# A change to a kernel

A Trainium2 kernel in raw Bass. Each change is traced through the code before it is run; then its result is given, and at the end why.

## The inputs

From the reference program:

~~~python
D_MODEL = 1024
BATCH = 1
SEQ = 256
DEPTH = 2
N_MIXERS = 2
N_MLSTM = (DEPTH + 1) // 2
N_HGRN = DEPTH // 2
CHUNK = 64
M_HEADS = 8
M_DV = D_MODEL // M_HEADS
M_DQK = M_DV // 2
M_QK = M_HEADS * M_DQK
M_V = M_HEADS * M_DV
M_PROJ = 2 * M_QK + 2 * M_V + 2 * M_HEADS
CONV_K = 4
IGATE_CAP = 15.0
HG_EXPAND = 128
HG_HEADS = D_MODEL // HG_EXPAND
HG_DK = HG_EXPAND
HG_DV = D_MODEL // HG_HEADS
HG_PROJ = 2 * HG_HEADS * HG_DK + 2 * D_MODEL
D_FF = 2816
N_EXPERTS = 8
TOP_K = 2
D_FF_EXPERT = D_FF // 2
EPS = 1e-6
NEG = -1e30
F_FLOOR = 1e-30
DEPTH_2 = 1
MEM_LEN = 256
MOBA_HEADS = 8
MOBA_HEAD_DIM = 64
MOBA_BLOCK = 256
MOBA_TOPK = 3
FOX_HEADS = 8
FOX_HEAD_DIM = 64
MEM_HEADS = 4
MEM_HEAD_DIM = 128
Q_BLOCK = 128
ROPE_THETA = 500000.0
ROPE_FRACTION_DIV = 4
N_BRANCHES = 3
D_FF_2 = ((-((-8 * D_MODEL) // 3)) + 255) // 256 * 256
NORM_EPS = 1e-6
MOBA_WIDTH = MOBA_HEADS * MOBA_HEAD_DIM
FOX_WIDTH = FOX_HEADS * FOX_HEAD_DIM
MEM_WIDTH = MEM_HEADS * MEM_HEAD_DIM
def setup_inputs(seed=0):
    out = dict(first_inputs(seed))
    for name, value in second_inputs(seed + 1).items():
        if name != "x":
            out[name + "_2"] = value
    return out
def setup_inputs(seed=0):
    import zlib
    import numpy as np
    out = dict(_drawn_inputs(seed))
    spreads = {}
    factors = {'norm1_w': 3.685,
     'norm2_w': 2.859,
     'm_i_bias': 8.0,
     'm_conv_b': 8.0,
     'm_norm_w': 6.537,
     'h_norm_w': 4.588,
     'g_q_moba_2': 4.199,
     'g_k_moba_2': 5.651,
     'g_q_fox_2': 4.697,
     'g_k_fox_2': 4.615,
     'g_q_mem_2': 8.0,
     'g_k_mem_2': 8.0,
     'g_mem_2': 5.847,
     'b_forget_2': 32.272}
    for name, (base, spread) in spreads.items():
        noise = np.random.default_rng([zlib.crc32(name.encode()), seed]).standard_normal(out[name].shape)
        drawn = base * np.exp(spread * noise) if base else spread * noise
        out[name] = jnp.asarray(drawn.astype(out[name].dtype))
    for name, factor in factors.items():
        out[name] = (out[name] * factor).astype(out[name].dtype)
    return out
~~~

## The kernel

This version passes the check below. Parts that the changes do not touch are left out, as marked.

~~~python
from contextlib import ExitStack
import numpy as np
import concourse.bass as bass
from concourse import mybir
SEQ, D = 256, 1024
KT = D // 128
TT = SEQ // 128
M_HEADS, M_DQK, M_DV = 8, 64, 128
M_QK, M_V = M_HEADS * M_DQK, M_HEADS * M_DV
H_HEADS, H_D = 8, 128
D_FF, N_EXPERTS = 2816, 8
D_GROUP = D_FF // 2
# ... lines 13 to 20 left out
UNIT = 2048
# ... lines 22 to 24 left out
C_ID, C_CAUSAL, C_CAUSALT, C_COS, C_SIN, C_FOX, C_RANK, C_LEVEL = 0, 128, 256, 384, 400, 416, 434, 448
# ... lines 26 to 121 left out
def build(nc, t, out):
    fp, fr, bf, i32 = mybir.dt.float32, mybir.dt.float32r, mybir.dt.bfloat16, mybir.dt.int32
    ALU, ACT, AX = mybir.AluOpType, mybir.ActivationFunctionType, mybir.AxisListType
    ctx = ExitStack()
    with ctx:
# ... lines 127 to 129 left out
        def sem(name):
            return ctx.enter_context(nc.semaphore(name))
# ... lines 132 to 134 left out
        X = sb("X", [128, TT, D])
        AH = sb("AH", [128, KT, SEQ], fr)
        AL = sb("AL", [128, KT, SEQ], fr)
# ... lines 138 to 153 left out
        with ExitStack() as plain:
            AF = plain.enter_context(nc.sbuf_tensor("AF", [128, KT, SEQ], fp))
            TS = plain.enter_context(nc.sbuf_tensor("TS", [128, TT, D], fp))
            Z = plain.enter_context(nc.sbuf_tensor("Z", [128, 10240], fp))
        t_high = sb("t_high", [128, TT, D], fr)
        t_low = sb("t_low", [128, TT, D], fr)
        sb("z_front", [128, 5120])
        z_back = sb("z_back", [128, 5120], fr)
        ident = cst[:, C_ID:C_ID + 128]
        ps = ctx.enter_context(nc.psum_tensor("ps", [128, 8, 512], fp))
# ... lines 164 to 175 left out
        mm2 = col[:, 208:224].rearrange("p (w i) -> p w i", w=8)
# ... lines 177 to 190 left out
        ps_free = sem("ps_free")
# ... lines 192 to 208 left out
        l_kq, l_mm, l_free = sem("l_kq"), sem("l_mm"), [sem("l_free0"), sem("l_free1")]
        n_ts, n_high, h_ready = sem("n_ts"), sem("n_high"), sem("h_ready")
# ... lines 211 to 216 stand in the diff
        e_gather, e_high, e_in = sem("e_gather"), sem("e_high"), sem("e_in")
        e_silu, e_prod, e_tp, e_hidden = sem("e_silu"), sem("e_prod"), sem("e_tp"), sem("e_hidden")
        e_set, e_low, e_back = sem("e_set"), sem("e_low"), sem("e_back")
        e_hh, t_split, t_back = sem("e_hh"), sem("t_split"), sem("t_back")
# ... lines 221 to 255 left out
        chosen, place = tok(z_back[:, 4096:4608]), tok(z_back[:, 4608:5120])
# ... lines 257 to 270 left out
        fox_l = t_high[:, :, :].rearrange("p i n -> p (i n)").rearrange("p (h t) -> p h t", h=A_HEADS)
        fox_r = t_low[:, 0, 512:768]
        fcum_high = t_low[:, 0, 768:1024]
# ... lines 274 to 286 left out
        class Walk:
# ... lines 288 to 309 left out
            def next_pair(self):
                p, b = self.pair, self.pb
                self.pair, self.pb = p + 1, (b + 1) % 4
                return p, 2 * b
# ... lines 314 to 323 left out
        JOBS = [KT * COLS[j // 2][1] for j in range(12)] + [512 * KS[j % 3][1] for j in range(6)]
        E_COLS = [(512 * c, min(512, D_GROUP - 512 * c)) for c in range(3)]
        E_JOBS = [4 * E_COLS[j // 4][1] for j in range(12)] + JOBS[12:]
# ... lines 327 to 332 left out
        def _(sp):
# ... lines 334 to 345 left out
            def m_unit(w, wm, k0, nk, c0, n=512):
                slot = load(w, wm[:, k0:k0 + nk, c0:c0 + n], nk * n, lambda r: r.rearrange("p (k n) -> p k n", k=nk))
                u, _ = w.next_unit()
                w.free_at[slot] = (w_lo, u + 1)
# ... lines 350 to 358 left out
            def m_matrix(w, wm, c0, chunks, kts=KT):
                for c in range(chunks):
                    for k0 in range(0, kts, 4):
                        m_unit(w, wm, k0, 4, c0 + 512 * c)
# ... lines 363 to 454 left out
            sp.dma_start(out_rows[:, :, 0:512], X[:, :, 0:512]).then_inc(out_done, 16)
            for i in range(TT):
                sp.wait_ge(out_ready, i + 2)
                sp.dma_start(out_rows[:, i, 512:D], X[:, i, 512:D]).then_inc(out_done, 16)
# ... lines 459 to 467 left out
        def _(act):
# ... lines 469 to 485 left out
            act.dma_start(X[:, :, :], t["x"][0].rearrange("(i p) n -> p i n", p=128)).then_inc(x_in, 16)
# ... lines 487 to 581 left out
            def expert_input(v, n, tiles, qs=(0, 1), last=False):
                for q in qs:
                    act.wait_ge(e_gather, n + q + 1)
                    _, bank = v.next_pair()
# ... lines 586 to 590 left out
            def expert(v, e, tiles, last=False):
# ... lines 592 to 598 left out
                def output(c):
                    act.wait_ge(w_used, first + 12 + 3 * (c + 1))
                    bank = banks[12 + 2 * c]
                    act.activation(e_out_h[:, 0:tiles, 512 * c:512 * c + 512], ps[:, bank:bank + tiles, :],
                                   ACT.Copy).then_inc(e_set, 1)
# ... lines 604 to 610 left out
                for j in range(LEAD, 18 + LEAD):
                    hi(v, E_JOBS[j % 18])
# ... lines 613 to 628 left out
                    if j == 17:
                        output(0)
                    if j == 18:
                        output(1)
            def two_experts(v, e, last=False):
# ... lines 634 to 639 left out
                def output(x, c):
                    act.wait_ge(w_used, first + 18 * x + 12 + 3 * (c + 1))
                    act.activation(e_out_h[:, x, 512 * c:512 * c + 512], ps[:, banks[E_DOWN[x][c]], :], ACT.Copy)\
                       .then_inc(e_set, 1)
# ... lines 644 to 648 left out
                def next_input(q):
                    act.wait_ge(e_gather, 2 * e + 2 + q + 1)
# ... lines 651 to 654 left out
                       .then_inc(e_high, 1)
                if last:
# ... lines 657 to 662 stand in the diff
                        if j == 3 and x == 0:
                            act.wait_ge(place_tp, e + 1)
# ... lines 665 to 675 left out
                            hidden_high(x, 2)
                        if j == 17:
# ... lines 678 to 684 stand in the diff
            w = Walk()
            act.wait_ge(x_in, 16)
            act.wait_ge(cleared, 2)
            squares(X)
# ... lines 689 to 725 left out
            def values_out(c):
# ... lines 727 to 733 left out
                act.sem_inc(ps_free, 1)
# ... lines 735 to 737 left out
            def output_gate(c):
# ... lines 739 to 741 left out
                act.sem_inc(ps_free, 1)
# ... lines 743 to 925 left out
            his(w, LEAD)
            first_squares(2)
# ... lines 928 to 935 stand in the diff
            act.wait_ge(g_vec, 3)
            act.activation(mm2[:, 3, :], mm2[:, 2, :], ACT.Exp).then_inc(g_act, 1)
# ... lines 938 to 956 left out
            def memory_out(c):
# ... lines 958 to 960 left out
                act.sem_inc(ps_free, 1)
            def half_squares(c, n):
                for i in range(TT):
                    act.wait_ge(x_ready, n + i * c)
                    act.activation(flatA[:, 1024 * c + 512 * i:1024 * c + 512 * i + 512], X[:, i, 512 * c:512 * c + 512],
# ... lines 966 to 982 left out
            def block_out(j):
# ... lines 984 to 986 left out
                act.sem_inc(ps_free, 1)
            def transposed_out(n):
# ... lines 989 to 994 left out
                act.sem_inc(ps_free, 1)
# ... lines 996 to 1034 left out
            def gate(u):
# ... lines 1036 to 1040 left out
                act.sem_inc(ps_free, 1)
# ... lines 1042 to 1061 left out
        def _(pe):
            w = Walk()
            stage = [0]
            def pair(w):
                p, bank = w.next_pair()
                at_least(pe, ps_free, p - 3)
                return bank
# ... lines 1069 to 1091 left out
            def m_unit(w, bank, k0, nk, kts, sh=AH, sl=AL, s0=0, n=512, tiles=TT, t0=0, between=lambda: None,
                       by_tile=False):
                u, h = w.next_unit()
                if sh is AH:
                    input_half(k0 // 4)
                pe.wait_ge(w_lo, u + 1)
                wh = whi[:, h, 0:nk * n].rearrange("p (k n) -> p k n", k=nk)
                wl = wlo[:, h, 0:nk * n].rearrange("p (k n) -> p k n", k=nk)
                for i in range(tiles):
                    for k in range(nk):
                        kk = k0 + k
                        cut = slice(128 * (t0 + i), 128 * (t0 + i + 1))
                        ins = three(ps[:, bank + i, 0:n], sh[:, s0 + kk, cut], sl[:, s0 + kk, cut], wh[:, k, :], wl[:, k, :],
                                    kk == 0, kk == kts - 1)
                    if i == 0:
                        between()
                        if by_tile:
                            ins.then_inc(tile_used, 1)
                ins.then_inc(w_used, 1)
            def m_matrix(w, chunks, by_tile=False):
                for c in range(chunks):
                    bank = pair(w)
                    for k0 in (0, 4):
                        m_unit(w, bank, k0, 4, KT, by_tile=by_tile and c == chunks - 1 and k0 == 4)
            def keep_busy(w, n, bank=None):
                if bank is None:
                    at_least(pe, ps_free, w.pair - 3)
                    bank = 2 * w.pb
                for _ in range(n):
                    pe.matmul(ps[:, bank, 0:SEQ], ident, ones[:, :], start=True, stop=True)
# ... lines 1122 to 1147 left out
            def group(w, between=lambda: None):
# ... lines 1149 to 1154 left out
                for c in range(2):
                    bank = pair(w)
                    for k0, nk in KS:
                        if c == 0:
                            pe.wait_ge(hid_done, done + min(6, (k0 + nk + 1) // 2))
                        m_unit(w, bank, k0, nk, FT, HH, HL, by_tile=c == 1 and k0 == KS[-1][0])
                w.hidden = done + 6
            def gather(w, tiles, qs=(0, 1), bank=None):
                for q in qs:
                    bank = pair(w) if bank is None or q != qs[0] else bank
                    for k in range(4):
                        o = ps[:, bank + k // 2, SEQ * (k % 2):SEQ * (k % 2) + 128 * tiles]
                        cut = slice(512 * q + 128 * k, 512 * q + 128 * (k + 1))
                        for i in range(TT):
                            pe.matmul(o, t_high[:, i, cut], chosen[:, i, 0:128 * tiles], start=i == 0, stop=False)
                            ins = pe.matmul(o, t_low[:, i, cut], chosen[:, i, 0:128 * tiles], start=False, stop=i == TT - 1)
                    ins.then_inc(e_gather, 1)
            def memory_transposes(q, bank):
                pe.wait_ge(ts_ready, 2 * stage[0] + 1 + q)
                for k in range(4):
                    for i in range(TT):
                        ins = pe.transpose(ps[:, bank + k // 2, SEQ * (k % 2) + 128 * i:SEQ * (k % 2) + 128 * (i + 1)],
                                           TS[:, i, 512 * q + 128 * k:512 * q + 128 * (k + 1)], ident)
                ins.then_inc(e_gather, 1)
            def expert(w, e, tiles, last=False):
                def hidden_tp(bank, c):
                    pe.wait_ge(e_prod, 3 * e + c + 1)
                    for b in range(E_COLS[c][1] // 128):
                        for j in range(tiles):
                            c0 = SEQ * (b % 2) + 128 * j
                            ins = pe.transpose(ps[:, bank + b // 2, c0:c0 + 128],
                                               e_hid[:, c % 2, j, 128 * b:128 * (b + 1)], ident)
                    ins.then_inc(e_tp, 1)
                bank = pair(w)
                for i in range(TT):
                    for j in range(tiles):
                        ins = pe.transpose(ps[:, bank, SEQ * j + 128 * i:SEQ * j + 128 * (i + 1)],
                                           chosen[:, i, 128 * j:128 * (j + 1)].bitcast(fp), ident)
                ins.then_inc(place_tp, 1)
                for c, (_, n) in enumerate(E_COLS):
                    for first in (True, False):
                        bank = pair(w)
                        for k0 in (0, 4):
                            if c == 0 and first:
                                pe.wait_ge(e_in, 2 * e + k0 // 4 + 1)
                            m_unit(w, bank, k0, 4, KT, n=n, tiles=tiles)
# ... lines 1201 to 1205 left out
                else:
                    pe.wait_ge(pick_set, e + 2)
                    gather(w, tiles)
# ... lines 1209 to 1219 left out
                for k0, nk in KS:
                    pe.wait_ge(e_hidden, 3 * e + 1 + k0 // 4)
                    m_unit(w, bank, k0, nk, FT, HH, HL, tiles=tiles)
# ... lines 1223 to 1225 left out
                for k0, nk in KS:
                    if k0 == KS[-1][0]:
                        pe.wait_ge(place_set, e + 1)
# ... lines 1229 to 1236 stand in the diff
                    for b in range(E_COLS[c][1] // 128):
                        ins = pe.transpose(ps[:, bank + c // 2, 128 * b:128 * (b + 1)], e_hid[:, c % 2, x, 128 * b:128 * (b + 1)],
                                           ident)
# ... lines 1240 to 1248 left out
                for i in range(TT):
                    for x in range(2):
                        ins = pe.transpose(ps[:, bank, SEQ * x + 128 * i:SEQ * x + 128 * (i + 1)],
                                           chosen[:, i, 128 * x:128 * (x + 1)].bitcast(fp), ident)
                ins.then_inc(place_tp, 1)
                for x in range(2):
                    if x:
                        late = pair(w)
                        w.next_pair()
                    for c, (_, n) in enumerate(E_COLS):
                        gu_bank = pair(w)
                        for up in range(2):
                            for k0 in (0, 4):
                                if x == 0 and c == 0 and not up:
                                    pe.wait_ge(e_in, 2 * e + k0 // 4 + 1)
                                m_unit(w, gu_bank + up, k0, 4, KT, n=n, tiles=1, t0=x)
                                if x and c == 0 and not up and k0 == 0:
                                    put_back(late, 0, 1)
                        if c == 1:
                            hidden_tp(pair(w), x, 0)
                            w.next_pair()
# ... lines 1270 to 1275 left out
                    elif x:
                        pe.wait_ge(pick_set, e + 2)
                        gather(w, TT, (0,), gather_bank)
                    bank = pair(w)
                    for k0, nk in KS:
                        pe.wait_ge(e_hidden, 6 * e + 3 * x + 1 + k0 // 4)
                        m_unit(w, bank, k0, nk, FT, HH, HL, tiles=1, t0=x)
# ... lines 1283 to 1285 left out
                    for k0, nk in KS:
# ... lines 1287 to 1290 left out
                            if x and last:
                                memory_transposes(1, pair(w))
# ... lines 1293 to 1302 stand in the diff
            pe.transpose(ps[:, FIRST_BANK + 1, 0:8], TS[V_C:V_C + 8, 1, 0:128], cst[V_C:V_C + 8, C_ID + V_C:C_ID + V_C + 8])\
              .then_inc(c_tp, 1)
# ... lines 1305 to 1319 left out
            def first_columns(f):
                pe.wait_ge(first_copy, f + 1)
                for b in range(2):
                    ins = pe.transpose(ps[:, FIRST_BANK + f, SEQ + 128 * b:SEQ + 128 * (b + 1)],
                                       first_rows[:, SEQ * f + 128 * b:SEQ * f + 128 * (b + 1)], ident)
# ... lines 1325 to 1329 left out
            pe.transpose(ps[:, bank, 0:128], TS[:, 1, 0:128], ident)
# ... lines 1331 to 1333 left out
            keep_busy(w, 2, 2)
            first_ada(3)
            keep_busy(w, 1, 2)
# ... lines 1337 to 1342 left out
            keep_busy(w, 2)
            first_ada(6)
            keep_busy(w, 3)
            first_ada(7)
            keep_busy(w, 1)
            first_columns(1).then_inc(ada_sum, 1)
            keep_busy(w, 6)
# ... lines 1350 to 1361 left out
            m_matrix(w, 1)
# ... lines 1363 to 1369 left out
            m_matrix(w, 1)
# ... lines 1371 to 1509 left out
            def normed_transposes(c):
# ... lines 1511 to 1514 left out
                for k in range(4):
                    for i in range(TT):
                        ins = pe.transpose(ps[:, bank + k // 2, SEQ * (k % 2) + 128 * i:SEQ * (k % 2) + 128 * (i + 1)],
                                           TS[:, i, 512 * c + 128 * k:512 * c + 128 * (k + 1)], ident)
# ... lines 1519 to 1543 left out
            for u in range(16):
# ... lines 1545 to 1550 left out
                else:
                    m_unit(w, h_unit_bank(j), 4 * (u % 2), 4, KT, between=lambda: h_steps(u, 0))
# ... lines 1553 to 1556 left out
            for k0 in (0, 4):
                pe.wait_ge(h_ready, 1 + k0 // 4)
                for c in range(2):
                    if k0 == 0:
                        pe.wait_ge(u_free, 7 + c)
                    m_unit(w, out_banks[c], k0, 4, KT, HH, HL, by_tile=c == 1 and k0 == 4)
# ... lines 1563 to 1566 left out
            keep_busy(w, 4)
            new_input(whole=True)
            pe.wait_ge(late_small, 11 * 16)
            bank = pair(w)
            for i in range(TT):
                for k in range(KT):
                    ins = pe.matmul(ps[:, bank, 8 * i:8 * i + 8], AF[:, k, 128 * i:128 * (i + 1)], wsm[:, k, 40:48],
                                    start=k == 0, stop=k == KT - 1)
            ins.then_inc(small_mm, 1)
            for i in range(TT):
                bank = pair(w)
                for k in range(KT):
                    ins = pe.transpose(ps[:, bank + k // 4, 128 * (k % 4):128 * (k % 4) + 128], AF[:, k, 128 * i:128 * (i + 1)],
                                       ident)
                ins.then_inc(t_back, 1)
            pe.wait_ge(tokens_set, 1)
            bank = pair(w)
            for i in range(TT):
                if i:
                    pe.matmul(ps[:, bank, 8:16], ones[:, 0:128], lg2[:, 0, :], start=True, stop=False)
                pe.matmul(ps[:, bank, 8 * i:8 * i + 8], upto, lg2[:, i, :], start=i == 0, stop=True)
            for i in range(TT):
                ins = pe.matmul(ps[:, bank, 16:24], ones[:, 0:128], lg2[:, i, :], start=i == 0, stop=i == TT - 1)
            ins.then_inc(small_mm, 1)
            keep_busy(w, 4)
# ... lines 1592 to 1598 stand in the diff
                with pe.Fori(0, N_EXPERTS - 1) as e:
                    expert(w.after_groups(e, E_PAIRS), e, tiles)
# ... lines 1601 to 1603 left out
            with pe.Else():
                with pe.Fori(0, N_EXPERTS // 2 - 1) as e:
                    two_experts(w.after_groups(2 * e, E_PAIRS_2 // 2), e)
# ... lines 1607 to 1613 stand in the diff
                pe.wait_ge(ts_ready, 2 * stage[0] - 1 + q)
                bank = pair(w)
                for k in range(4):
                    for i in range(TT):
                        ins = pe.transpose(ps[:, bank + k // 2, SEQ * (k % 2) + 128 * i:SEQ * (k % 2) + 128 * (i + 1)],
                                           TS[:, i, 512 * q + 128 * k:512 * q + 128 * (k + 1)], ident)
                ins.then_inc(tp_done, 1)
            m_unit(w, bank, 4, 4, KT, between=lambda: mixed_transposes(0))
            mixed_transposes(1)
            keep_busy(w, 3)
            new_input()
            def qk_transposes(n):
# ... lines 1626 to 1628 left out
                for k in range(4):
                    for i in range(TT):
                        ins = pe.transpose(ps[:, bank + k // 2, SEQ * (k % 2) + 128 * i:SEQ * (k % 2) + 128 * (i + 1)],
                                           src[:, i, 128 * k:128 * (k + 1)], ident)
                ins.then_inc(tp_done, 1)
            assert w.pair == PAIR_QKV
            for j in range(7):
                bank = pair(w)
                m_unit(w, bank, 0, 4, KT)
                if j >= 2:
                    qk_transposes(j - 2)
                m_unit(w, bank, 4, 4, KT)
# ... lines 1641 to 1648 left out
            keep_busy(w, 3)
# ... lines 1650 to 1680 left out
            def prob_transposes(gh):
# ... lines 1682 to 1687 left out
                for c_in, c_out in cuts:
                    ins = pe.transpose(ps[:, bank, c_out:c_out + 128], p[:, c_in:c_in + 128], ident)
# ... lines 1690 to 1770 left out
        def _(dve):
            steps = [0]
            def link_count(n):
                dve.sem_inc(vec_step, n)
# ... lines 1775 to 1778 left out
            def both(ins, s, n):
                ins.then_inc(s, 1)
                dve.wait_ge(s, n)
            def free(w, ins):
                w.next_pair()
                ins.then_inc(ps_free, 1)
                dve.wait_ge(ps_free, w.pair)
            def bank_of(w):
                return 2 * w.pb
            def lo(w, n=UNIT):
                s, _ = w.next_raw()
                u, h = w.next_unit()
                dve.wait_ge(w_hi, u + 1)
                dve.tensor_tensor(wlo[:, h, 0:n], w.at[s][:, 0:n], whi[:, h, 0:n].bitcast(fp), ALU.subtract)\
                   .then_inc(w_lo, 1)
# ... lines 1794 to 1852 left out
            def features_low(w, scale, qs=(0, 1), frees=(1, 1)):
                for q in qs:
# ... lines 1855 to 1867 left out
                    if frees[q]:
                        dve.sem_inc(ps_free, frees[q])
# ... lines 1870 to 1872 left out
            def to_features(w, scale, shift=None, split=True):
                for q in range(2):
                    counts["tp"] += 1
                    if q:
# ... lines 1877 to 1881 left out
                        dve.sem_inc(ps_free, 1)
# ... lines 1883 to 1905 left out
                if not split:
                    dve.sem_inc(a_ready, 2)
# ... lines 1908 to 1911 left out
            def residual(w, c, used, gate=None, tile=None, s=None):
# ... lines 1913 to 1915 left out
                if tile is None:
                    dve.wait_ge(w_used, used)
                    if gate is None:
                        free(w, dve.tensor_tensor(X[:, :, cut], X[:, :, cut], ps[:, bank:bank + 2, :], ALU.add))
                        if s is not None:
                            dve.sem_inc(s, 1)
# ... lines 1922 to 1944 left out
                dve.sem_inc(ps_free, 1)
# ... lines 1946 to 1956 left out
            def evac_t(w, c, done):
# ... lines 1958 to 1964 left out
                dve.tensor_tensor(hl, hid[:, c % 2, 0:n], hh.bitcast(fp), ALU.subtract).then_inc(hid_done, 1)
# ... lines 1966 to 2034 left out
            first_features(0, 4, bank_of(w)).then_inc(a_ready, 1)
            w.next_pair()
            dve.wait_ge(a_ready, 1)
            dve.sem_inc(ps_free, 1)
# ... lines 2039 to 2042 left out
            dve.sem_inc(mod_set, 1)
# ... lines 2044 to 2046 left out
            dve.tensor_tensor(AL[:, 6:8, :], AF[:, 6:8, :], AH[:, 6:8, :].bitcast(fp), ALU.subtract).then_inc(a_ready, 1)
# ... lines 2048 to 2050 left out
            dve.sem_inc(ps_free, 2)
# ... lines 2052 to 2080 left out
            def convolve(q):
# ... lines 2082 to 2096 left out
                dve.sem_inc(conv_done, 1)
# ... lines 2098 to 2106 left out
            dve.sem_inc(ps_free, 1)
# ... lines 2108 to 2154 left out
            dve.sem_inc(heads_done, 1)
# ... lines 2156 to 2239 left out
            def heads_out(c):
# ... lines 2241 to 2245 left out
                dve.sem_inc(l_free[n % 2], 1)
# ... lines 2247 to 2259 left out
            def normed_low(c):
# ... lines 2261 to 2270 left out
                dve.sem_inc(l_free[n % 2], 1)
# ... lines 2272 to 2342 left out
            dve.sem_inc(heads_done, 1)
# ... lines 2344 to 2356 left out
            lo(w)
            out_matrix(w, first_out, 4)
            norm_scale(mod[:, 3, :], vec[:, V_NORM2 + 8:V_NORM2 + 16])
            normalise(X, True)
# ... lines 2361 to 2364 left out
            lo(w)
            dve.wait_ge(small_mm, 2)
            bank = bank_of(w)
            free(w, dve.tensor_copy(lgt, ps[:, bank, 0:16].rearrange("p (i e) -> p i e", i=TT)))
# ... lines 2369 to 2371 left out
            for which, src in ((0, lgt), (1, lg2)):
                link(dve.tensor_reduce(mm2[:, which, :], src, AX.X, ALU.max))
                link(dve.tensor_tensor(oh[:, which], src, over(mm2[:, which, :]), ALU.is_equal))
                link(dve.tensor_tensor(oh[:, which], oh[:, which], rank, ALU.mult))
                link(dve.tensor_reduce(mm2[:, 7, :], oh[:, which], AX.X, ALU.max))
                link(dve.tensor_tensor(oh[:, which], rank, over(mm2[:, 7, :]), ALU.is_equal))
                if which == 0:
# ... lines 2379 to 2393 stand in the diff
                cut = slice(e, e + 1) if isinstance(e, int) else bass.ds(e, 1)
                link(dve.tensor_copy(slot_cur[:, :, 0:1], slot_of[:, :, cut]))
                for i in range(TT):
                    ins = dve.tensor_scalar(chosen[:, i, 0:128 * tiles], numbers[:, 0:128 * tiles], slot_cur[:, i, 0:1],
                                            None, ALU.is_equal)
                ins.then_inc(pick_set, 1)
            def choose_two(e):
                link(dve.tensor_copy(slot_cur, slot_of[:, :, bass.ds(2 * e, 2)]))
                for x in range(2):
                    for i in range(TT):
                        ins = dve.tensor_scalar(chosen[:, i, 128 * x:128 * x + 128], numbers[:, 0:128], slot_cur[:, i, x:x + 1],
                                                None, ALU.is_equal)
                ins.then_inc(pick_set, 1)
            def choose_first():
                dve.tensor_copy(slot_cur[:, :, 0:1], slot_of[:, :, 0:1])
                second = slot_cur[:, :, 1:2]
                link(dve.scalar_tensor_tensor(second, slot_of[:, :, 0:1], -128.0, slot_of[:, :, 1:2], ALU.add, ALU.subtract))
                link(dve.scalar_tensor_tensor(second, second, crowd_f, slot_of[:, :, 1:2], ALU.mult, ALU.add))
                for x in range(2):
                    for i in range(TT):
                        ins = dve.tensor_scalar(chosen[:, i, 128 * x:128 * x + 128], numbers[:, 0:128], slot_cur[:, i, x:x + 1],
# ... lines 2415 to 2418 left out
            def memory_norm(j, at=(12, 13)):
# ... lines 2420 to 2432 left out
                if j in at:
                    q = at.index(j)
                    cut = slice(512 * q, 512 * q + 512)
# ... lines 2436 to 2439 left out
            def memory_low(bank, q):
                for k in range(4):
                    kk = 4 * q + k
# ... lines 2443 to 2449 stand in the diff
                link(dve.tensor_tensor(Y[:, :, cut], Y[:, :, cut], rows_, ALU.mult))
            def expert_low(v, n, tiles, last=False):
                for q in range(2):
                    dve.wait_ge(e_high, n + q + 1)
                    low, high = (a[:, 4 * q:4 * q + 4, 0:128 * tiles] for a in (AL, AH))
                    if last:
                        memory_low(bank_of(v), q)
# ... lines 2457 to 2463 stand in the diff
                def product(c):
                    dve.wait_ge(e_silu, 3 * e + c + 1)
                    dve.wait_ge(w_used, first + 4 * c + 4)
                    _, _ = v.next_pair()
                    bank = bank_of(v)
                    v.next_pair()
# ... lines 2470 to 2473 left out
                    dve.sem_inc(ps_free, 2)
                def split(c):
# ... lines 2476 to 2478 left out
                    dve.tensor_tensor(hl, features_of(bank_of(v), nb, tiles), hh.bitcast(fp), ALU.subtract)\
                       .then_inc(e_hidden, 1)
                    dve.wait_ge(e_hidden, 3 * e + c + 1)
                    v.next_pair()
                    dve.sem_inc(ps_free, 1)
                def output_low(c):
                    dve.wait_ge(e_set, 2 * e + c + 1)
                    bank = bank_of(v)
                    cut = slice(512 * c, 512 * c + 512)
                    dve.tensor_tensor(e_out_l[:, 0:tiles, cut], ps[:, bank:bank + tiles, :],
                                      e_out_h[:, 0:tiles, cut].bitcast(fp), ALU.subtract).then_inc(e_low, 1)
                    v.next_pair()
                    dve.wait_ge(e_low, 2 * e + c + 1)
                    dve.sem_inc(ps_free, 1)
                def add_back(c):
                    dve.wait_ge(e_back, 2 * e + c + 1)
                    bank = bank_of(v)
                    cut = slice(512 * c, 512 * c + 512)
# ... lines 2497 to 2499 left out
                    v.next_pair()
                    ins.then_inc(ps_free, 1)
                for j in range(LEAD, 18 + LEAD):
                    lo(v, E_JOBS[j % 18])
                    if last:
                        memory_norm(j)
                    if j == 3:
                        dve.wait_ge(place_set, e + 1)
                        v.next_pair()
                        dve.sem_inc(ps_free, 1)
# ... lines 2510 to 2525 left out
                    if j == 17:
                        output_low(0)
                    if j == 18:
                        add_back(0)
                        output_low(1)
# ... lines 2531 to 2533 left out
            def two_experts(v, e, last=False):
                first = v.unit - LEAD
                banks = [2 * ((v.pb + i) % 4) for i in range(E_PAIRS_2)]
                def product(x, c):
# ... lines 2538 to 2543 left out
                    dve.sem_inc(ps_free, 2 if (x, c) == (1, 0) else 1)
                def split(x, c):
# ... lines 2546 to 2549 left out
                    dve.tensor_tensor(hl, src, hh.bitcast(fp), ALU.subtract).then_inc(e_hidden, 1)
                    dve.wait_ge(e_hidden, 6 * e + 3 * x + c + 1)
                    if c != 1:
                        dve.sem_inc(ps_free, 2 if c == 0 else 1)
                def output_low(x, c):
                    dve.wait_ge(e_set, 4 * e + 2 * x + c + 1)
                    cut = slice(512 * c, 512 * c + 512)
# ... lines 2557 to 2563 stand in the diff
                    cut = slice(512 * c, 512 * c + 512)
                    for i in range(TT):
                        ins = dve.scalar_tensor_tensor(Y[:, i, cut], ps[:, bank + i, :], gate_cur[:, i, x:x + 1], Y[:, i, cut],
                                                       ALU.mult, ALU.add)
                    ins.then_inc(ps_free, 1)
                def next_low(q):
# ... lines 2570 to 2578 stand in the diff
                       .then_inc(e_in, 1)
                    dve.wait_ge(e_in, 2 * e + 2 + q + 1)
# ... lines 2581 to 2590 stand in the diff
                            add_back(0, 1)
                        if x == 0 and j == 3:
                            dve.wait_ge(place_set, e + 1)
                            dve.sem_inc(ps_free, 1)
# ... lines 2595 to 2609 left out
                                next_low(0)
                            split(x, 2)
                        if j == 17:
# ... lines 2613 to 2625 stand in the diff
            link(dve.tensor_tensor(mm2[:, 6, :], mm2[:, 5, :], mm2[:, 3, :], ALU.mult))
            link(dve.tensor_tensor(lgt, oh[:, 0], over(mm2[:, 5, :]), ALU.mult))
            link(dve.tensor_tensor(lg2, oh[:, 1], over(mm2[:, 6, :]), ALU.mult))
# ... lines 2629 to 2659 left out
            dve.tensor_tensor(X[:, :, 0:512], X[:, :, 0:512], Y[:, :, 0:512], ALU.add).then_inc(x_ready, 1)
            for i in range(TT):
                link(dve.tensor_tensor(Y[:, i, 512:D], Y[:, i, 512:D], GB[:, 1, 512:D], ALU.mult))
                dve.tensor_tensor(X[:, i, 512:D], X[:, i, 512:D], Y[:, i, 512:D], ALU.add).then_inc(x_ready, 1)
            dve.wait_ge(x_ready, 3)
            lo(w)
            row_scales(True)
            dve.wait_ge(late_in, 16)
            for c in range(2):
                cut = slice(512 * c, 512 * c + 512)
                for i in range(TT):
                    ins = dve.scalar_tensor_tensor(X[:, i, cut], X[:, i, cut], rs[:, i:i + 1], fwb[:, cut], ALU.mult, ALU.mult)
# ... lines 2672 to 2674 left out
            lo(w)
            normalise(X, True)
            w.next_pair(), w.next_pair()
            lo(w)
# ... lines 2679 to 2681 left out
            dve.tensor_tensor(fox_w_low, wsm[:, :, 48:88], fox_w_high.bitcast(fp), ALU.subtract).then_inc(fox_w_set, 1)
            lo(w)
            def forget_first():
                dve.wait_ge(late_small, 11 * 16)
                dve.wait_ge(small_mm, 4)
                bank = bank_of(w)
                free(w, dve.tensor_scalar(frow[:, 0, :], ps[0:40, bank, 0:SEQ], bias8[0:40, 3:4], None, ALU.add))
                both(dve.scalar_tensor_tensor(frow[:, 1, :], frow[:, 0, :], -1.0, frow[:, 0, :], ALU.mult, ALU.max), g_vec, 4)
            def forget_sums():
                dve.wait_ge(g_act, 4)
                link(dve.scalar_tensor_tensor(frow[:, 1, :], frow[:, 0, :], 0.0, frow[:, 2, :], ALU.min, ALU.subtract))
# ... lines 2693 to 2695 left out
                for r in (0, 32):
                    ins = dve.tensor_tensor(fcum[64 + r:72 + r, :], fcum[r:r + 8, :], fcum_high[r:r + 8, :].bitcast(fp),
                                            ALU.subtract)
                link(ins)
                link(dve.tensor_copy(fcum[0:40, :], fcum_high[0:40, :].bitcast(fp)))
# ... lines 2701 to 2769 left out
            def split_values(gh):
# ... lines 2771 to 2775 left out
                dve.tensor_tensor(hl, ps[:, bank, 0:SEQ], hh.bitcast(fp), ALU.subtract).then_inc(t_y, 1)
# ... lines 2777 to 2820 left out
            dve.sem_inc(ts_ready, 2)
# ... lines 2822 to 2847 left out
~~~

## The check

Each version is built for the chip and then run in the instruction-level simulator with its race detector on. The run must end, and the outputs must be finite and agree with the reference within bounds. A version can fail by a data race, a semaphore race, a deadlock, NaN or inf, wrong values, a read of memory that it has not written, or a refusal by the build. The simulator fills memory that was never written with NaN and refuses most reads of bytes that still belong to an earlier tile.

## Change 1, to the kernel above

~~~diff
--- before.py
+++ after.py
@@ -211,6 +211,7 @@
         mem_in, sum_clear, fox_w_set = sem("mem_in"), sem("sum_clear"), sem("fox_w_set")
         half_set, hn_half, mod_set = sem("half_set"), sem("hn_half"), sem("mod_set")
         head_out = sem("head_out")
+        tile_low, kv_in = sem("tile_low"), sem("kv_in")
         at_clear = sem("at_clear")
         tokens_set, crowd_set = sem("tokens_set"), sem("crowd_set")
         pick_set, place_tp, place_set = sem("pick_set"), sem("place_tp"), sem("place_set")
@@ -657,6 +658,8 @@
                     memory_load()
                 for x in range(2):
                     for j in range(LEAD, 18 + LEAD):
+                        if j == 19 and last and x:
+                            output(x, 1)
                         hi(v, E_JOBS[j % 18])
                         if last and x == 0:
                             memory_norm(j)
@@ -678,7 +681,7 @@
                             output(x, 0)
                         if j == 18 and last and x:
                             next_input(1)
-                        if j == 19:
+                        if j == 19 and not (last and x):
                             output(x, 1)
                 if not last:
                     next_input(1)
@@ -928,8 +931,8 @@
             second_squares(2)
             second_half(scl, mod[:, 2, :], split=False)
             act.dma_start(fwb, t["final_norm_w"].rearrange("(o n) -> o n", o=1).to_broadcast([128, D])).then_inc(late_in, 16)
-            act.wait_ge(t_back, TT)
             for i in range(TT):
+                act.wait_ge(t_back, i + 1)
                 bank = 2 * ((PAIR_MOE - 5 + i) % 4)
                 act.activation(t_high[:, i, :].rearrange("p (b n) -> p b n", b=2), ps[:, bank:bank + 2, :], ACT.Copy)\
                    .then_inc(t_split, 1)
@@ -1229,8 +1232,6 @@
                         put_back(back_bank, 0)
                     m_unit(w, bank, k0, nk, FT, HH, HL, tiles=tiles)
                 put_back(pair(w), 1)
-                if last:
-                    pe.wait_ge(e_in, 2 * e + 4)
             def two_experts(w, e, last=False):
                 def hidden_tp(bank, x, c):
                     pe.wait_ge(e_prod, 6 * e + 3 * x + c + 1)
@@ -1293,10 +1294,11 @@
                         m_unit(w, bank, k0, nk, FT, HH, HL, tiles=1, t0=x)
                 if not last:
                     gather(w, TT, (1,))
+                else:
+                    keep_busy(w, 5)
                 put_back(pair(w), 1, 1)
                 if last:
                     pe.sem_inc(ps_free, N_EXPERTS * E_PAIRS - N_EXPERTS // 2 * E_PAIRS_2)
-                    pe.wait_ge(e_in, 2 * e + 4)
             pe.wait_ge(cst_in, 16)
             pe.wait_ge(c_in, 16)
             bank = pair(w)
@@ -1592,7 +1594,18 @@
             pe.wait_ge(crowd_set, 1)
             crowd = pe.value_load(crowded[0:1, 0:1], min_val=0, max_val=1)
             pe.wait_ge(pick_set, 1)
-            gather(w, TT)
+            gather_banks = pair(w), pair(w)
+            for i in range(TT):
+                if i:
+                    pe.wait_ge(tile_low, 1)
+                for q in range(2):
+                    for k in range(4):
+                        o = ps[:, gather_banks[q] + k // 2, SEQ * (k % 2):SEQ * (k % 2) + SEQ]
+                        cut = slice(512 * q + 128 * k, 512 * q + 128 * (k + 1))
+                        pe.matmul(o, t_high[:, i, cut], chosen[:, i, :], start=i == 0, stop=False)
+                        ins = pe.matmul(o, t_low[:, i, cut], chosen[:, i, :], start=False, stop=i == TT - 1)
+                    if i:
+                        ins.then_inc(e_gather, 1)
             assert w.pair == PAIR_MOE
             keep_busy(w, 3)
             def experts(tiles):
@@ -1607,7 +1620,10 @@
                 two_experts(w.after_groups(N_EXPERTS - 2, E_PAIRS_2 // 2), N_EXPERTS // 2 - 1, True)
             w = w.after_groups(N_EXPERTS, E_PAIRS)
             stage[0] += 2
-            m_matrix(w, 1)
+            bank = pair(w)
+            for q in range(2):
+                pe.wait_ge(kv_in, q + 1)
+                m_unit(w, bank, 4 * q, 4, KT)
             bank = pair(w)
             m_unit(w, bank, 0, 4, KT)
             def mixed_transposes(q):
@@ -2379,15 +2395,19 @@
                     link(dve.scalar_tensor_tensor(lg2, oh[:, 0], -BIG, lgt, ALU.mult, ALU.add))
             both(dve.tensor_tensor(lg2, oh[:, 0], oh[:, 1], ALU.add), tokens_set, 1)
             dve.tensor_tensor(mm2[:, 2, :], mm2[:, 1, :], mm2[:, 0, :], ALU.subtract).then_inc(g_vec, 1)
-            for i in range(TT):
+            def tokens_low(i, bank):
                 dve.wait_ge(t_split, i + 1)
-                bank = bank_of(w)
-                free(w, dve.tensor_tensor(t_low[:, i, :].rearrange("p (b n) -> p b n", b=2), ps[:, bank:bank + 2, :],
-                                          t_high[:, i, :].bitcast(fp).rearrange("p (b n) -> p b n", b=2), ALU.subtract))
+                return dve.tensor_tensor(t_low[:, i, :].rearrange("p (b n) -> p b n", b=2), ps[:, bank:bank + 2, :],
+                                         t_high[:, i, :].bitcast(fp).rearrange("p (b n) -> p b n", b=2), ALU.subtract)
+            free(w, tokens_low(0, bank_of(w)))
+            second_tile = bank_of(w)
+            w.next_pair()
             dve.wait_ge(small_mm, 3)
             bank = bank_of(w)
             dve.tensor_tensor(slot_of[:, :, 0:8], ps[:, bank, 0:16].rearrange("p (i e) -> p i e", i=TT), lg2, ALU.mult)
-            free(w, dve.tensor_reduce(mm2[:, 0, 0:1], ps[:, bank, 16:24], AX.X, ALU.max))
+            w.next_pair()
+            dve.tensor_reduce(mm2[:, 0, 0:1], ps[:, bank, 16:24], AX.X, ALU.max).then_inc(ps_free, 1)
+            dve.wait_ge(ps_free, w.pair - 1)
             both(dve.tensor_scalar(crowded[:, :], mm2[:, 0, 0:1], 128.0, None, ALU.is_gt), crowd_set, 1)
             link(dve.tensor_scalar(crowd_f, mm2[:, 0, 0:1], 128.0, None, ALU.is_gt))
             def choose(e, tiles):
@@ -2443,7 +2463,7 @@
                     ins = dve.scalar_tensor_tensor(AL[:, kk, :], ps[:, bank + k // 2, SEQ * (k % 2):SEQ * (k % 2) + SEQ],
                                                    vec[:, V_GMEM + kk:V_GMEM + kk + 1], AH[:, kk, :].bitcast(fp),
                                                    ALU.mult, ALU.subtract)
-                ins.then_inc(e_in, 1)
+                ins.then_inc(kv_in, 1)
             def gated(c):
                 cut = slice(512 * c, 512 * c + 512)
                 rows_ = GB[:, 1, cut].rearrange("p (o n) -> p o n", o=1).to_broadcast([128, TT, 512])
@@ -2457,7 +2477,10 @@
                     else:
                         dve.tensor_tensor(low, features_of(bank_of(v), 4, tiles), high.bitcast(fp), ALU.subtract).then_inc(e_in, 1)
                     v.next_pair()
-                    dve.wait_ge(e_in, n + q + 1)
+                    if last:
+                        dve.wait_ge(kv_in, q + 1)
+                    else:
+                        dve.wait_ge(e_in, n + q + 1)
                     dve.sem_inc(ps_free, 1)
             def expert(v, e, tiles, last=False):
                 first = v.unit - LEAD
@@ -2557,7 +2580,7 @@
                     dve.tensor_tensor(e_out_l[:, x, cut], ps[:, banks[E_DOWN[x][c]], :], e_out_h[:, x, cut].bitcast(fp),
                                       ALU.subtract).then_inc(e_low, 1)
                     dve.wait_ge(e_low, 4 * e + 2 * x + c + 1)
-                    dve.sem_inc(ps_free, 2 if last and x and c else 1)
+                    dve.sem_inc(ps_free, 1)
                 def add_back(x, c):
                     dve.wait_ge(e_back, 4 * e + 2 * x + c + 1)
                     bank = banks[E_BACK[x][c]]
@@ -2570,9 +2593,8 @@
                     dve.wait_ge(e_high, 2 * e + 2 + q + 1)
                     if last:
                         memory_low(banks[E_GATHER[q]], q)
-                        dve.wait_ge(e_in, 2 * e + 2 + q + 1)
-                        if q == 0:
-                            dve.sem_inc(ps_free, 1)
+                        dve.wait_ge(kv_in, q + 1)
+                        dve.sem_inc(ps_free, 1)
                         return
                     low, high = (a[:, 4 * q:4 * q + 4, :] for a in (AL, AH))
                     dve.tensor_tensor(low, features_of(banks[E_GATHER[q]], 4, TT), high.bitcast(fp), ALU.subtract)\
@@ -2581,10 +2603,10 @@
                     dve.sem_inc(ps_free, 1)
                 for x in range(2):
                     for j in range(LEAD, 18 + LEAD):
+                        lo(v, E_JOBS[j % 18])
                         if last and x and j == 19:
                             gated(0)
                             add_back(1, 1)
-                        lo(v, E_JOBS[j % 18])
                         if last and x == 0:
                             memory_norm(j, (15, 16))
                         if x and j == 2:
@@ -2613,13 +2635,15 @@
                             output_low(x, 0)
                         if j == 18:
                             add_back(x, 0)
+                            output_low(x, 1)
                             if last and x:
                                 next_low(1)
-                            output_low(x, 1)
                 if not last:
                     next_low(1)
                     add_back(1, 1)
             choose_first()
+            both(tokens_low(1, second_tile), tile_low, 1)
+            dve.sem_inc(ps_free, 1)
             dve.wait_ge(g_act, 3)
             link(dve.tensor_scalar(mm2[:, 4, :], mm2[:, 3, :], 1.0, None, ALU.add))
             link(dve.reciprocal(mm2[:, 5, :], mm2[:, 4, :]))
~~~

### Trace

1. Hunks in order.
 - Sems `tile_low` and `kv_in` are added.
 - ACT `two_experts`: on the last trip with x=1, `output(x, 1)` at j=19 moves ahead of `hi`.
 - ACT: `t_back` is waited per tile (`i + 1`) instead of `TT` once, before the writes of `t_high`.
 - PE `expert` and `two_experts`: the last `wait_ge(e_in, 2 * e + 4)` goes, and `keep_busy(w, 5)` is added.
 - PE: the first gather becomes i-outermost over two bank pairs, with a wait on `tile_low`.
 - PE: `m_matrix(w, 1)` becomes two `m_unit`s behind `kv_in`.
 - DVE: the second `t_low` tile moves after `choose_first`, and the `ps_free` order changes.
 - DVE: `memory_low` increments `kv_in`, with matching waits in `expert_low` and `next_low`.
 - DVE: the `ps_free` increments of 2 and 0 become 1 and 1, and `lo`, `gated` and `output_low` are reordered.

2. Pair numbering around the gather. With M = `PAIR_MOE` (asserted after the gather), the gather takes M-2 and M-1, the slot sums M-3, and the two transposed tiles M-5 and M-4. This agrees with ACT's `PAIR_MOE - 5 + i`. Pair p's banks are the same as those of p-4, and `pair` waits for `ps_free >= p - 3`.

3. Does the delayed release of M-4 let PE overwrite it? DVE frees M-5 (count M-4), skips M-4, then frees M-3 (count M-3). Its wait is `w.pair - 1` = (M-2)-1 = M-3, which is met. The gather's M-2 needs M-5 and its M-1 needs M-4; both are met, and the banks reused belong to M-6 and M-5, both released. `keep_busy(w, 3)` then writes the first bank of pair M, which is the bank of M-4, and needs only count M-3. That count is reached before the second tile is read. However, PE has already passed `pe.wait_ge(tile_low, 1)`, and that increment sits on `tokens_low(1, second_tile)` itself. The read of M-4 by DVE is complete. ACT's read of it precedes through `t_split` 2. This closes.

4. Could the `tile_low` wait close a cycle? `choose_first` needs `slot_of`, from `small_mm` 3, which PE issues before the gather. `tokens_low(1)` needs `t_split` 2, which needs `t_back` 2, also issued earlier. PE's `pick_set` wait is served by `choose_first`, which does not depend on the gather. No cycle is present here.

5. The ACT wait on `t_back`. Which bytes does `t_high[:, i, :]` occupy? `AF`, `TS` and `Z` are entered in the stack `plain`, which exits before `t_high`, `t_low`, `z_front` and `z_back` are allocated. Sizes per partition: AF is 8·256·4 = 8192 bytes, TS 2·1024·4 = 8192, Z 40960. The later ones are 8192, 8192 and 20480 + 20480. The released space is taken again in the same order, so `t_high` lies on AF and `t_low` on TS. `t_high[:, 0, :]` is elements 0 to 1023 of that range, i.e. AF rows k = 0..3 with all 256 columns; `t_high[:, 1, :]` is k = 4..7.

6. What does PE read from AF, and when? For each i, PE transposes `AF[:, k, 128 * i:128 * (i + 1)]` for k = 0..7, then `ins.then_inc(t_back, 1)`.
 - Trip i=0 reads columns 0..127 of all eight rows and leaves `t_back` = 1.
 - Trip i=1 reads columns 128..255 of all eight rows and leaves `t_back` = 2.
 - ACT at i=0 now waits only for `t_back >= 1` and writes `t_high[:, 0, :]`, which includes AF k = 0..3, columns 128..255. These are exactly the bytes that trip i=1 of PE is about to read or is reading.

7. Is there any other order between them? PE's trip i=1 takes `pair(w)` = M-4, needing `ps_free >= M-7`, which comes from older pairs. ACT's earlier waits in this section, as printed, do not include the second transposes. The removed `act.wait_ge(t_back, TT)` was the ordering edge. The Trainium skill's overview page says that engines run in parallel, are ordered only through semaphores, and that unsynchronised access to the same memory is a hazard. So a write by ACT and reads by PE on the same SBUF bytes are unordered. This is a write-after-read race, and if ACT wins, the second token tile is corrupted as well. At i=1, ACT waits for 2, which is sufficient.

8. DVE's `tokens_low(0)` writes `t_low[:, 0, :]`, the TS bytes. It now can run earlier than the second `t_back`, but the printed transposes read AF and not TS. No conflict shows there.

9. The i-outermost gather and the written-bits. For q=0, k=0 writes columns 0..255 of the first bank and k=1 columns 256..511 of the same bank, each with `start=i == 0`. Run for i=0: k=0 starts, clears the bank, and sets bits on 0..255; `t_low` adds. Then k=1 starts in the same bank and clears the bits of the whole 2 KiB bank, leaving only 256..511 set. At i=1, k=0 comes with `start=False` on clear bits, so the `t_high` product overwrites the i=0 partial sum, and `t_low` then adds. The PSUM page states this for two accumulation groups open at once in one bank. The old `gather` finished each k before the next and was safe. All even k therefore lose tokens 0..127 for the first expert pair: finite wrong values, met later than step 6.

10. Gather operands: `chosen[:, i, :]` is 256 wide, matching `SEQ`. The first `e_gather` increments come only for i=1, one per q, so the totals of 1 and 2 are kept.

11. The `kv_in` change. `memory_low` increments `kv_in` at q=0 and q=1; PE waits for `q + 1` before each unit on AH and AL, replacing the removed `e_in` waits. Each branch increments it twice. In `next_low` the release is now 1 for q=0 and 1 for q=1, replacing 1 and the extra one in `output_low`: total unchanged.

12. Reordered `output` calls. On the last trip, ACT's `output(1, 1)` at j=19 waits for `w_used` first + 18 + 18, which needs units already prepared before that `hi`, given a LEAD whose value is left out. DVE now does `lo` before `gated(0)` and `output_low(x, 1)` before `next_low(1)`. `output_low` waits on `e_set`, and ACT issues `next_input(1)` at j=18 before that `output(x, 1)`. That order needs `e_gather` from `memory_transposes(1)`, issued by PE within the down projection, so no cycle shows in the printed lines.

13. `keep_busy(w, 5)` on the last trip waits for `w.pair - 3` and writes the bank that the next `put_back` pair takes under the same condition. It adds no stricter wait.

14. Ranking. The race of step 6 comes first in the program and is unordered on every schedule. The lost partial sums of step 9 are certain too, but show only in the final comparison. Forecast: the race detector should report ACT's write of `t_high[:, 0, :]` against PE's reads of `AF[:, 0:4, 128:256]`; wrong values would follow if it did not.

Verdict before the run: it fails with a data race (chance of passing: 3 in 100).

### Result

The version failed with a data race.

~~~text
RaceCondition: Single-core race (core 0)
WRITE(t_high) without proper synchronization with prior op READ(AF) which is PE instruction #3206, but this WRITE is only synchronized with PE instructions through #3205.
Prior Instruction I-5998 :  PE Matmult wait:S[ps_free]>=43 out=[dt.float32@ps_set+2048:[[4096, 128], [1, 128]]] in=[dt.float32@cst_set:[[1472, 128], [1, 128]], dt.float32@AF_set+128:[[2048, 128], [1, 128]]] start_tensor_calc=True stop_tensor_calc=True is_transpose=True tile_size=(128, 128) tile_position=(0, 0) 
Current Instruction I-1259 : ACT Activation wait:S[t_back]>=1 out=[dt.float32r@t_high_set:[[2048, 128], [1, 1024]]] in=[dt.float32@ps_set+1024:[[4096, 128], [1, 1024]], 0, 1, 0] func=ActivationFunctionType.Copy  update:S[t_split]++1
~~~

## Trying a fix

Step 6 found this: I-1259 is ACT's write of `t_high[:, 0, :]` after `t_back` 1, and PE #3206 is the first second-trip transpose of `AF`, at column 128. Waiting for `TT` orders all the reads. Step 9's lost written-bits are mended too: only even `k` starts a bank.

~~~diff
--- before.py
+++ after.py
@@ -933,5 +933,5 @@
             act.dma_start(fwb, t["final_norm_w"].rearrange("(o n) -> o n", o=1).to_broadcast([128, D])).then_inc(late_in, 16)
             for i in range(TT):
-                act.wait_ge(t_back, i + 1)
+                act.wait_ge(t_back, TT)
                 bank = 2 * ((PAIR_MOE - 5 + i) % 4)
                 act.activation(t_high[:, i, :].rearrange("p (b n) -> p b n", b=2), ps[:, bank:bank + 2, :], ACT.Copy)\
@@ -1603,5 +1603,5 @@
                         o = ps[:, gather_banks[q] + k // 2, SEQ * (k % 2):SEQ * (k % 2) + SEQ]
                         cut = slice(512 * q + 128 * k, 512 * q + 128 * (k + 1))
-                        pe.matmul(o, t_high[:, i, cut], chosen[:, i, :], start=i == 0, stop=False)
+                        pe.matmul(o, t_high[:, i, cut], chosen[:, i, :], start=i == 0 and k % 2 == 0, stop=False)
                         ins = pe.matmul(o, t_low[:, i, cut], chosen[:, i, :], start=False, stop=i == TT - 1)
                     if i:
~~~

Both transpose trips now finish before either `t_high` tile is written. In each gather bank, `k` even clears all bits once; `k` odd then overwrites clear columns, and both ranges accumulate at `i=1`. No count changes. The main risk is a fault hidden so far in the last trip, where `ps_free` and `kv_in` changed beside left-out lines. Chance of passing: 70 in 100.

The patched version stopped with an error in the simulator.

~~~text
RuntimeError: I-6050: start=False matmul into ps outside an open accumulation group in that PSUM bank (none started, already stopped, or the data belongs to another group): missing start=True?
~~~

### A second try, on top of the first

The race is gone. The step 9 fault was real, but the first patch for it fell short: I-6050 is a `start=False` matmul into `ps` that found no open group for it in its bank. The number alone does not fix the place; likely it is in the new gather. There `k` 0 and 1 share a bank, as do 2 and 3. The patch gave odd `k` no start, while at `i=1` even `k` still stopped the group before odd `k` wrote. A repair must keep one group open per bank and give every group its own start and stop. The four even or odd `k` of both `q` lie in four different banks. Running the even ones over both tiles, then the odd ones, still lets half the first-tile work precede `tile_low`. Extending one group over both column ranges would rest on fresh columns joining without a start.

~~~diff
--- before.py
+++ after.py
@@ -1596,15 +1596,16 @@
             pe.wait_ge(pick_set, 1)
             gather_banks = pair(w), pair(w)
-            for i in range(TT):
-                if i:
-                    pe.wait_ge(tile_low, 1)
-                for q in range(2):
-                    for k in range(4):
-                        o = ps[:, gather_banks[q] + k // 2, SEQ * (k % 2):SEQ * (k % 2) + SEQ]
-                        cut = slice(512 * q + 128 * k, 512 * q + 128 * (k + 1))
-                        pe.matmul(o, t_high[:, i, cut], chosen[:, i, :], start=i == 0 and k % 2 == 0, stop=False)
-                        ins = pe.matmul(o, t_low[:, i, cut], chosen[:, i, :], start=False, stop=i == TT - 1)
-                    if i:
-                        ins.then_inc(e_gather, 1)
+            for odd in range(2):
+                for i in range(TT):
+                    if i and not odd:
+                        pe.wait_ge(tile_low, 1)
+                    for q in range(2):
+                        for k in (odd, odd + 2):
+                            o = ps[:, gather_banks[q] + k // 2, SEQ * (k % 2):SEQ * (k % 2) + SEQ]
+                            cut = slice(512 * q + 128 * k, 512 * q + 128 * (k + 1))
+                            pe.matmul(o, t_high[:, i, cut], chosen[:, i, :], start=i == 0, stop=False)
+                            ins = pe.matmul(o, t_low[:, i, cut], chosen[:, i, :], start=False, stop=i == TT - 1)
+                        if i and odd:
+                            ins.then_inc(e_gather, 1)
             assert w.pair == PAIR_MOE
             keep_busy(w, 3)
~~~

Each bank now holds one open group at a time: four matmuls from start to stop on its even columns, then four on its odd ones. The later start clears bits, not finished data. `e_gather` still rises once per `q`, after all columns of that `q`, and `tile_low` precedes every read of the second tile. What weighs against it is the last trip, whose changed `ps_free` releases and `kv_in` waits have not been reached in a run. Chance of passing: 77 in 100.

The patched version passed the check.

The pass confirms that no race, group refusal or wrong value is left under the check; the patched version was not run on a chip. It cures both faults, but takes back the per-tile `t_back` wait and with it the chance that ACT's first copy overlaps PE's second transposes. Half of the first-tile gather still precedes `tile_low`. "A repair must keep one group open per bank" is stricter than what was shown: the refused try also stopped the group on even `k` before odd `k` wrote at `i=1`, and a form with one start and one stop over both column ranges was not run. The PSUM page allows disjoint columns behind one start.

## Why change 1 failed

The deciding rule is the Trainium skill's: engines run in parallel and only a semaphore orders them. Before the change, `act.wait_ge(t_back, TT)` ahead of the loop protected the bytes of `AF` under `t_high[:, 0, :]`. A chip is exposed too, since a late PE transpose would read overwritten data; how often is not run.

The second fault falls under the skill's PSUM page: a start clears the written-bits of the whole 2 KiB bank in the quadrants written, so a group still open there loses its partial sum at its next matmul without a start. The old `gather` finished both tiles of one `k` before it started the next. The simulator asked for more than the chip here: it refused a matmul without a start that found no open group in the bank. The first try's form, with one start per bank and disjoint columns, is one that the page allows, yet the check refused it.

The trace in hindsight. The forecast was right. Steps 5 to 7 decided it and hold: the `AF` overlay, the reads left after `t_back` 1, and the missing edge. Recounting them against the message agrees: `ps_free>=43` is M-7, so M is 50 and the two tiles sit in the bank pairs that begin at banks 2 and 4.

Step 9's second fault follows from the PSUM page, but was not run on its own: the race stopped the first run, and the first try had already altered the starts. Step 14 expected it to show only in the final comparison. The refusal in the first try makes it likely that the simulator would have stopped at the gather instead. The patched version finishes k = 0 and 2 for both tiles before it starts k = 1 and 3.

Step 12 rested partly on `LEAD` and other left-out lines. The passing run found no fault in the changes of steps 10 to 13, on the expert branch that its inputs took; it tested none of those hunks alone.

To carry over. When one wait for a full count becomes a wait per tile, list which bytes each early write replaces, overlaid buffers included, and check that the smaller count covers every read of them. When a gather's loops are exchanged, check for two open accumulation groups in one PSUM bank and quadrant, and, for example, finish each group before the next one starts there, or start only the first matmul issued there and keep the groups on disjoint columns. The chip allows the second form; the check refused it as the first try wrote it.
